# A change to a kernel

A Trainium2 kernel in raw Bass. Each change is traced through the code before it is run; then its result is given, and at the end why.

## The inputs

From the reference program:

~~~python
D_MODEL = 1024
BATCH = 1
SEQ = 1024
DEPTH = 2
CTX_LEN = 256
GRID_W = 64
EXPAND = 2
D_INNER = EXPAND * D_MODEL
D_A = D_INNER // 2
D_B = D_INNER - D_A
N_HEADS_A = 4
HEAD_DIM_A = D_A // N_HEADS_A
N_GROUPS_B = 4
GROUP_B = D_B // N_GROUPS_B
N_GROUPS_C = 4
GROUP_C = D_INNER // N_GROUPS_C
POOL_WINDOWS = (2, 4, 8, 16)
CONV_W = 3
CHUNK = 64
N_GATES = 4 * N_HEADS_A
W_IN_EVEN = 5 * D_A + 2 * D_B + N_GATES
W_IN_ODD = 2 * D_INNER
EPS = 1e-6
kernel_name = 'hybrid_mlstm_fourier_pool_dit'
f32 = jnp.float32
_drawn_inputs = setup_inputs
def setup_inputs(seed: int = 0) -> dict:
    key = jax.random.key(seed)
    ks = jax.random.split(key, 20)
    n_even = (DEPTH + 1) // 2
    n_odd = DEPTH // 2
    nrm = jax.random.normal
    x = nrm(ks[0], (BATCH, SEQ, D_MODEL), f32)
    c = nrm(ks[1], (BATCH, D_MODEL), f32)
    ctx = nrm(ks[2], (BATCH, CTX_LEN, D_MODEL), f32)
    c_ctx = nrm(ks[3], (D_MODEL,), f32)
    ada_w = nrm(ks[4], (DEPTH, D_MODEL, 3 * D_MODEL), f32) * (0.5 * D_MODEL ** -0.5)
    ada_b = 0.02 * nrm(ks[5], (DEPTH, 3 * D_MODEL), f32)
    norm_g = 1.0 + 0.1 * nrm(ks[6], (DEPTH, D_MODEL), f32)
    win_even = nrm(ks[7], (n_even, D_MODEL, W_IN_EVEN), f32) * (D_MODEL ** -0.5)
    i_bias = 0.1 * nrm(ks[8], (n_even, 2, N_HEADS_A), f32)
    f_bias = jnp.linspace(3.0, 6.0, N_HEADS_A, dtype=f32) + 0.1 * nrm(ks[9], (n_even, 2, N_HEADS_A), f32)
    gate_b_even = jnp.stack([i_bias[:, 0], f_bias[:, 0], i_bias[:, 1], f_bias[:, 1]], axis=1).reshape(n_even, N_GATES)
    conv_qk_even = nrm(ks[10], (n_even, CONV_W, 2 * D_A), f32) * (CONV_W ** -0.5)
    head_norm_even = 1.0 + 0.1 * nrm(ks[11], (n_even, D_A), f32)
    fourier_w_even = nrm(ks[12], (n_even, N_GROUPS_B, GROUP_B, GROUP_B), f32) * (GROUP_B ** -0.5)
    wout_even = nrm(ks[13], (n_even, D_INNER, D_MODEL), f32) * (D_INNER ** -0.5)
    win_odd = nrm(ks[14], (n_odd, D_MODEL, W_IN_ODD), f32) * (D_MODEL ** -0.5)
    pool_w_odd = nrm(ks[15], (n_odd, N_GROUPS_C, GROUP_C, GROUP_C), f32) * (GROUP_C ** -0.5)
    pool_scale_odd = 1.0 + 0.1 * nrm(ks[16], (n_odd, D_INNER), f32)
    wout_odd = nrm(ks[17], (n_odd, D_INNER, D_MODEL), f32) * (D_INNER ** -0.5)
    final_g = 1.0 + 0.1 * nrm(ks[18], (D_MODEL,), f32)
    return {'x': x, 'c': c, 'ctx': ctx, 'c_ctx': c_ctx, 'ada_w': ada_w, 'ada_b': ada_b, 'norm_g': norm_g,
            'win_even': win_even, 'gate_b_even': gate_b_even, 'conv_qk_even': conv_qk_even,
            'head_norm_even': head_norm_even, 'fourier_w_even': fourier_w_even, 'wout_even': wout_even,
            'win_odd': win_odd, 'pool_w_odd': pool_w_odd, 'pool_scale_odd': pool_scale_odd,
            'wout_odd': wout_odd, 'final_g': final_g}
def setup_inputs(seed=0):
    import zlib
    import numpy as np
    out = dict(_drawn_inputs(seed))
    spreads = {}
    factors = {'ctx': 4.536, 'c_ctx': 2.78, 'head_norm_even': 4.202, 'pool_scale_odd': 2.984}
    for name, (base, spread) in spreads.items():
        noise = np.random.default_rng([zlib.crc32(name.encode()), seed]).standard_normal(out[name].shape)
        drawn = base * np.exp(spread * noise) if base else spread * noise
        out[name] = __import__('jax').numpy.asarray(drawn.astype(out[name].dtype))
    for name, factor in factors.items():
        out[name] = (out[name] * factor).astype(out[name].dtype)
    return out
~~~

## The kernel

This version passes the check below. Parts that the changes do not touch are left out, as marked.

~~~python
from contextlib import ExitStack
import numpy as np
import concourse.bass as bass
from concourse import mybir
F32 = mybir.dt.float32
F32R = mybir.dt.float32r
ALU = mybir.AluOpType
ACT = mybir.ActivationFunctionType
P = 128
D = 1024
KB = D // P
T = 1024
TC = 256
HALF = 512
HEADS = 4
DH = 256
# ... lines 17 to 22 left out
NCC, NCX = TC // CHUNK, T // CHUNK
NCH = NCC + NCX
BIG = 1e30
RADIX = 4
TF = T // RADIX
# ... lines 28 to 30 left out
ADA_CREDIT = 2
CREDIT = 8
STEP_CREDIT = 96
class Steps:
    def __init__(self, sem, base, names, times=1):
        self.sem, self.base, self.names, self.times = sem, base, list(names), times
# ... lines 37 to 39 left out
    def at(self, name, i=0):
        return self.base + i * len(self.names) + self.index[name] + 1
    @property
    def end(self):
        return self.base + self.times * len(self.names)
    def done(self, ins, name):
        assert self.names[self.next % len(self.names)] == name, (name, self.names[self.next % len(self.names)])
        self.next += 1
        ins.then_inc(self.sem, 1)
# ... lines 49 to 52 left out
def program(nc, x, c, ctx_in, c_ctx, ada_w, ada_b, norm_g, win_even, gate_b, conv_qk, head_norm, fourier_w,
# ... lines 54 to 56 left out
    with stack:
        def sem(name):
            return stack.enter_context(nc.semaphore(name))
        cursor = [-(-nc.sbuf_base // 64) * 64]
        def at(name, shape, dt, offset):
            return nc.alloc_sbuf_tensor_at(name, shape, dt, offset=offset)
        def size(shape):
            return -(-int(np.prod(shape[1:])) * 4 // 32) * 32
        def fixed(name, shape, dt=F32):
            t = at(name, shape, dt, cursor[0])
            cursor[0] += size(shape)
            return t
        class Region:
            def __init__(self, start):
                self.at = start
            def __call__(self, name, shape, dt=F32):
                t = at(name, shape, dt, self.at)
                self.at += size(shape)
                assert self.at <= nc.sbuf_usable_end, (name, self.at)
                return t
        ident = fixed("ident", [P, P])
        ones = fixed("ones", [P, P])
        mask = fixed("mask", [P, 2, CHUNK])
# ... lines 80 to 92 stand in the diff
        resid = fixed("resid", [P, KB, T])
        arena = cursor[0]
        ADA_B, NORM_G, FINAL_G, HEAD_G, POOL_S, C_VEC, CONV = 0, 48, 64, 72, 80, 96, P
        r = Region(arena)
        hc_hi = r("hc_hi", [P, KB, TC], F32R)
# ... lines 98 to 128 stand in the diff
        k_t = r("k_t", [P, 2, TC + T])
        k_tok = r("k_tok", [P, NCH, DH])
        v_tok = r("v_tok", [P, NCH, DH + 1])
        cst = r("cst", [P, 2, 2, DH + 1])
        gg = r.at
# ... lines 134 to 141 left out
        dn = r("dn", [P, 2, 4])
# ... lines 143 to 187 left out
        ps = [stack.enter_context(nc.psum_tensor(f"ps{i}", [P, 2, HALF], F32)) for i in range(4)]
        g_dram = nc.dram_tensor("g_scratch", [8, TC + T], F32)
        s_dram = nc.dram_tensor("s_scratch", [8, 2 * NCH], F32)
        w_landed = [sem("w_landed0"), sem("w_landed1")]
        w_high = sem("w_high")
        w_ready = sem("w_ready")
        unit_done = sem("unit_done")
        unit_out = sem("unit_out")
# ... lines 196 to 207 stand in the diff
        c_gbc = sem("c_gbc")
        c_four = sem("c_four")
        c_fw = sem("c_fw")
        c_inv = sem("c_inv")
        c_out = [sem("c_out0"), sem("c_out1")]
        DIRS = (0, 1)
        pos = {"pe": STEP_CREDIT, "act": STEP_CREDIT, "dve": STEP_CREDIT}
        sems = {"pe": pe_step, "act": act_step, "dve": dve_step}
# ... lines 216 to 222 left out
        NT = T // P
        st_vec = stage({"pe": ["vecT"], "act": ["silu_c"], "dve": ["vec"]})
        st_tok = stage({"pe": ["t0", "t1"], "act": ["c0", "c1"]}, NT // 2)
        st_tokc = stage({"pe": ["t0", "t1"], "act": ["c0", "c1"]})
        st_gain = stage({"dve": ["gain"]})
        def norm_stage(parts, last=False):
# ... lines 229 to 240 left out
                        v.append(f"lo{n}{k - 1}")
                if not last:
                    v.append(f"lo{n}{KB - 1}")
            return stage({"pe": ["sum0"] + [f"s{n}{k}" for n in range(1, parts) for k in range(KB)],
                          "act": a, "dve": v})
# ... lines 246 to 252 stand in the diff
            head_act.append(f"silu_{n}")
        for n in ("k", "v"):
            head_pe += [f"{n}T0", f"{n}T1"]
            head_dve += [f"{n}tok0", f"{n}tok1"]
        SEQ = [(j, d) for j in range(NCH) for d in DIRS]
# ... lines 258 to 299 left out
        we = win_even[0].rearrange("(k p) m -> p k m", p=P)
# ... lines 301 to 310 left out
        def accumulate(act, u, ev, layer, SD, i, last=1):
            for m in range(KB):
                act.wait_ge(unit_done, u + m + 1 + CREDIT)
                act.wait_ge(dve_step, SD.at(f"acc{m - 2}" if m >= 2 else f"z{m}" if m < last else f"z{m}b", i))
                act.activation(ev[m % 2][:], ps[m % 2][:].rearrange("p a b -> p (a b)"), ACT.Identity,
                               scale=mod[:, layer, 16 + m, 0:1], bias=zero[:]).then_inc(unit_out, 1)
        def gather(dve, dst, i):
            for n, bank in enumerate((ps[2][:, 1, :], ps[3][:, 0, :], ps[3][:, 1, :])):
                cnt = min(4, NCH - 4 * n)
                ins = dve.tensor_copy(dst[:, 4 * n:4 * n + cnt, i * P:(i + 1) * P],
# ... lines 321 to 328 left out
        def _(sp):
            sp.dma_start(ident[:], tab_ident).then_inc(c_const, 16)
            sp.dma_start(mask[:], tab_mask).then_inc(c_const, 16)
            sp.wait_ge(rows_clear, 1)
            rows = lambda a: a.rearrange("(k p) -> k p", p=P)
            for t, a0, n, src in ((0, ADA_B, 48, ada_b.rearrange("l (k p) -> (l k) p", p=P)),
# ... lines 335 to 339 left out
                sp.dma_start(vrow[a0:a0 + n, t, :], src).then_inc(c_vec, 16)
            def ada(lay, i):
                for j in range(2):
                    sp.wait_ge(ada_used, 6 * lay + 2 * i + j - 1 + ADA_CREDIT)
                    sp.dma_start(ada_buf[j][:], ada_v[:, lay, :, bass.ds(2 * i + j, 1), :].rearrange(
                        "p k b m -> p k (b m)")).then_inc(c_ada[j], 16)
            def tokens(i):
# ... lines 347 to 369 stand in the diff
            with sp.Fori(0, HEADS) as h:
                b = h * len(HEAD_UNITS)
                for n, part in enumerate((0, 1, 2, 3, 4)):
                    for i in range(2):
                        load(b + 2 * n + i, i, we[:, :, bass.ds(h * DH + part * D + i * P, P)], KB)
                for i in range(2):
                    load(b + 10 + i, i, woe[:, bass.ds(2 * h, 2), i * 512:(i + 1) * 512], 2)
            with sp.Fori(0, GROUPS) as g:
                b = g * len(FOUR_UNITS) + B_FOUR
                for n, part in enumerate((5, 6)):
                    for i in range(2):
                        load(b + 2 * n + i, i, we[:, :, bass.ds(g * DH + part * D + i * P, P)], KB)
                    if n == 0:
                        sp.wait_ge(pe_step, st_four["pe"].at("cf", g - 1))
# ... lines 384 to 397 left out
            for i in range(NT // 2):
                for j in range(2):
                    sp.wait_ge(act_step, st_end["act"].at(f"c{j}", i))
                    sp.dma_start(out[0, (2 * i + j) * P:(2 * i + j + 1) * P, :], o_tok[j][:]).then_inc(c_out[j], 16)
            for j in range(2):
                sp.wait_ge(c_out[j], 16 * (NT // 2))
        @block.gpsimd
        def _(pool):
            pool.memset(ones[:], 1.0).then_inc(act_step, STEP_CREDIT)
# ... lines 407 to 413 stand in the diff
                ubase, bbase = base
                per, nb = sum(units), len(units)
                for j in range(nb):
                    before = sum(units[:j - 1]) if j >= 1 else -units[-1]
                    s = j % 2
                    pool.wait_ge(w_landed[s], 16 * (i * (nb // 2) + (bbase + j) // 2 + 1))
                    pool.wait_ge(unit_done, i * per + ubase + before + CREDIT)
                    pool.tensor_tensor(w_hi[s][:], w_raw[s][:], zero[:].to_broadcast([P, D]), ALU.add
                                       ).then_inc(w_high, 1)
# ... lines 423 to 428 stand in the diff
                split((U_FOUR, B_FOUR), i, FOUR_UNITS)
            with pool.Fori(0, GROUPS) as i:
                split((U_POOL, B_POOL), i, POOL_UNITS)
        @block.tensor
        def _(pe):
            def three(dst, ah, al, bh, bl, start, stop):
                pe.matmul(dst, ah, bh, start=start, stop=False)
                pe.matmul(dst, ah, bl, start=False, stop=False)
                return pe.matmul(dst, al, bh, start=False, stop=stop)
# ... lines 438 to 441 left out
            def token_tile(st, i, j, landed):
                pe.wait_ge(c_tok[j], landed)
                pe.wait_ge(act_step, st["act"].at(f"c{j}", i - 1) if st is st_tok
                           else st_tok["act"].at(f"c{j}", NT // 2 - 1))
                for k in range(KB):
# ... lines 447 to 470 stand in the diff
                    if n == 0:
                        pe.wait_ge(dve_step, st["dve"].at(f"add{KB - 1}"))
                        st["pe"].done(pe.matmul(bank, ones[:], total[:, 0:width], start=True, stop=True), "sum0")
                    else:
                        for k in range(KB):
                            pe.wait_ge(act_step, st["act"].at(f"sq{n}{k}"))
                            st["pe"].done(pe.matmul(bank, ones[:], sq[k % 2][:, 0:width],
# ... lines 478 to 500 stand in the diff
            def begin(b):
                pe.wait_ge(w_ready, b + 1 + CREDIT)
            def unit(s, u, lhs, rhs, ks, ready=None, after_half=None):
                pe.wait_ge(unit_out, u - 1 + CREDIT)
                bank = ps[s]
                for half in range(2):
                    if ready:
                        pe.wait_ge(dve_step, ready[half])
# ... lines 509 to 517 left out
            pe.wait_ge(dve_step, st_gate["dve"].end)
            with pe.Fori(0, HEADS) as h:
                b, u = h * len(HEAD_UNITS), h * HU
                SA, SD, SP_ = st_head["act"], st_head["dve"], st_head["pe"]
                def project(n, context=None, after_half=None):
                    begin(b + n)
                    if context is not None:
                        pe.wait_ge(ctx_out, h * 4 + context + 1)
# ... lines 526 to 535 left out
                def turn(src, name):
                    for ch in range(NCH):
                        col = ch * P
                        bank = (ps[2][:, 1, :], ps[3][:, 0, :], ps[3][:, 1, :])[col // HALF]
                        m = pe.transpose(bank[:, col % HALF:col % HALF + P], src[:, ch * P:(ch + 1) * P], ident[:])
                    SP_.done(m, name)
                def second_keys(_):
                    pe.wait_ge(act_step, SA.at("silu_k1", h))
                    pe.wait_ge(dve_step, SD.at("ktok0", h))
                    turn(k_t[:, 1, :], "kT1")
                pe.wait_ge(act_step, SA.at("silu_k0", h))
                turn(k_t[:, 0, :], "kT0")
                project(5, 3, after_half=second_keys)
                pe.wait_ge(ctx_out, h * 4 + 4)
# ... lines 550 to 552 left out
                pe.wait_ge(ctx_out, h * 4 + 5)
# ... lines 554 to 568 left out
                for s, (j, d) in enumerate(SEQ):
# ... lines 570 to 579 left out
                    if j < NCH - 1:
                        pe.wait_ge(act_step, SA.at(f"kw{j}{d}", h))
# ... lines 582 to 587 left out
                for i in range(2):
                    pe.wait_ge(dve_step, SD.at(f"h{NCH - 1}1", h))
# ... lines 590 to 596 left out
                for i in range(2):
                    pe.wait_ge(act_step, SA.at(f"sq{i}", h))
# ... lines 599 to 609 left out
            with pe.Fori(0, GROUPS) as g:
# ... lines 611 to 628 left out
                for n, (arr, tb) in enumerate(((0, 0), (0, 1), (2, 0), (2, 1), (3, 0), (1, 0), (3, 1), (1, 1))):
                    bank = ps[2 + (n % 4) // 2][:, n % 2, :]
# ... lines 631 to 636 left out
                for i in range(2):
                    pe.wait_ge(dve_step, SD.at("V7", g))
                    for rr in range(RADIX):
                        dst = ps[2 + i][:, rr // 2, (rr % 2) * TF:(rr % 2 + 1) * TF]
# ... lines 641 to 683 left out
        def _(act):
            def flat(bank):
                return bank[:].rearrange("p a b -> p (a b)")
# ... lines 687 to 699 left out
            def norm(st, parts, sq, t_, rs):
                last = parts[0][4] is None
                def square(n, k):
                    src, t0, width = parts[n][:3]
                    if n == 0 and k >= 2:
                        act.wait_ge(dve_step, st["dve"].at(f"add{max(k - 2, 1)}"))
                    elif n and k >= 2:
                        act.wait_ge(pe_step, st["pe"].at(f"s{n}{k - 2}"))
                    elif n > 1:
                        act.wait_ge(pe_step, st["pe"].at(f"s{n - 1}{KB - 2 + k}"))
                    elif n:
                        act.wait_ge(dve_step, st["dve"].at(f"add{KB - 1}"))
                    st["act"].done(act.activation(sq[k % 2][:, 0:width], src[:, k, t0:t0 + width], ACT.Square),
                                   f"sq{n}{k}")
                def root(n):
                    act.wait_ge(pe_step, st["pe"].at(f"s{n}{KB - 1}" if n else "sum0"))
                    if n:
                        act.wait_ge(dve_step, st["dve"].at(f"t{n - 1}{KB - 1}"))
                    width = parts[n][2]
                    st["act"].done(act.activation(rs[:, 0:width], ps[2 + n // 2][:, n % 2, 0:width], ACT.Sqrt,
                                                  scale=1.0 / D, bias=eps[:]), f"std{n}")
                for k in range(KB):
                    square(0, k)
                root(0)
                for n, (src, t0, width, shift, hi) in enumerate(parts):
                    for k in range(KB):
                        if not last:
                            act.wait_ge(dve_step, st["dve"].at(f"t{n}{k}"))
                            st["act"].done(act.activation(hi[:, k, t0:t0 + width], t_[(n * KB + k) % 3][:, 0:width],
                                                          ACT.Identity, bias=shift(k)), f"hi{n}{k}")
                        if n + 1 < len(parts):
                            square(n + 1, k)
                    if n + 1 < len(parts):
                        root(n + 1)
# ... lines 734 to 738 left out
            SG = st_gate
# ... lines 740 to 770 left out
            with act.Fori(0, HEADS) as h:
# ... lines 772 to 777 left out
                for n, name in enumerate(("q0", "q1", "k0", "k1", "v0", "v1")):
# ... lines 779 to 791 left out
                    if name[0] == "q":
                        ins = act.activation(q_t[:, i, :], cv[:, TC:TC + T], ACT.Silu)
                    else:
                        ins = act.activation(k_t[:, i, :], cv[:], ACT.Silu)
# ... lines 796 to 799 left out
                for s, (j, d) in enumerate(SEQ):
                    if j < NCH - 1:
                        if j > 0:
                            act.wait_ge(pe_step, SPE.at(f"U{j - 1}{d}", h))
# ... lines 804 to 815 left out
                for i in range(2):
                    act.wait_ge(unit_done, u + 7 + i + CREDIT)
                    if i == 0:
                        act.wait_ge(act_step, SA.at(f"I{NCH - 1}1", h))
                    act.activation(ev_a[i][:], flat(ps[i]), ACT.Sigmoid).then_inc(unit_out, 1)
# ... lines 821 to 824 left out
                act.activation(ev_a[0][:], flat(ps[0]), ACT.Silu).then_inc(unit_out, 1)
                act.wait_ge(pe_step, SPE.at("hsum", h))
# ... lines 827 to 829 left out
            act.wait_ge(dve_step, st_head["dve"].end)
# ... lines 831 to 834 left out
            with act.Fori(0, GROUPS) as g:
                u = g * FU + U_FOUR
                SA, SD, SPE = st_four["act"], st_four["dve"], st_four["pe"]
                for i in range(2):
                    act.wait_ge(unit_done, u + 1 + i + CREDIT)
                    act.copy(u_f[:, i, :], flat(ps[i])).then_inc(unit_out, 1)
                act.wait_ge(pe_step, SPE.at("cf", g))
# ... lines 842 to 844 left out
                act.activation(ev_f[0][:], flat(ps[0]), ACT.Silu).then_inc(unit_out, 1)
                for i in range(2):
                    act.wait_ge(pe_step, SPE.at(f"Y{i}", g))
# ... lines 848 to 851 left out
            act.wait_ge(dve_step, st_four["dve"].end)
            norm(st_n1, [(resid, n * HALF, HALF, lambda k: mod[:, 1, k, 0:1], h_hi) for n in range(2)],
                 m_sq, m_t, m_rs)
            act.wait_ge(dve_step, st_n1["dve"].end)
            with act.Fori(0, GROUPS) as g:
# ... lines 857 to 861 left out
                act.drain()
                for m in range(4):
                    act.wait_ge(unit_done, u + 1 + m + CREDIT)
                    act.copy(u_p[:, m, :], flat(ps[m % 2])).then_inc(unit_out, 1)
# ... lines 866 to 868 left out
                def gate(m):
                    act.wait_ge(unit_done, u + 5 + m + CREDIT)
                    act.activation(ev_p[m][:], flat(ps[m % 2]), ACT.Silu).then_inc(unit_out, 1)
# ... lines 872 to 880 left out
                for m in range(3):
# ... lines 882 to 884 left out
                    act.activation(u_p[:, m, :], flat(ps[m % 2]), ACT.Identity, scale=p_scale[:, m:m + 1],
                                   bias=zero[:]).then_inc(unit_out, 1)
# ... lines 887 to 889 left out
                act.wait_ge(pe_step, st_pool["pe"].at("half", g))
# ... lines 891 to 895 left out
                act.activation(u_p[:, 3, b], ps[1][:, 1, :], ACT.Identity, scale=p_scale[:, 3:4],
                               bias=zero[:]).then_inc(unit_out, 1)
# ... lines 898 to 901 left out
            act.wait_ge(dve_step, st_pool["dve"].end)
            norm(st_n2, [(resid, n * HALF, HALF, None, None) for n in range(2)], m_sq, m_t, m_rs)
            for i in range(NT // 2):
                for j in range(2):
                    act.wait_ge(pe_step, st_end["pe"].at(f"t{j}", i))
                    if i:
                        act.wait_ge(c_out[j], 16 * i)
                    st_end["act"].done(act.copy(o_tok[j][:], flat(ps[2 + j])), f"c{j}")
        @block.vector
# ... lines 911 to 923 stand in the diff
                                                vec[:, NORM_G + 8 * lay:NORM_G + 8 * lay + 8], ALU.add, ALU.mult)
            modulate(0, 6 + ADA_CREDIT)
# ... lines 926 to 938 stand in the diff
                    dve.drain()
                    def low(k):
                        dve.wait_ge(act_step, st["act"].at(f"hi{n}{k}"))
                        st["dve"].done(dve.scalar_tensor_tensor(lo[:, k, t0:t0 + width],
                                                                t_[(n * KB + k) % 3][:, 0:width],
                                                                shift(k), hi[:, k, t0:t0 + width].bitcast(F32),
                                                                ALU.add, ALU.subtract), f"lo{n}{k}")
                    for k in range(KB):
                        cell = src[:, k, t0:t0 + width]
                        turn = n * KB + k
                        if hi is not None and turn >= 3:
                            dve.wait_ge(dve_step, st["dve"].at(f"lo{(turn - 3) // KB}{(turn - 3) % KB}"))
                        st["dve"].done(dve.scalar_tensor_tensor(cell if hi is None else t_[turn % 3][:, 0:width], cell,
                                                                gain_col(k), rs[:, 0:width], ALU.mult, ALU.mult),
                                       f"t{n}{k}")
                        if k >= 1 and hi is not None:
# ... lines 955 to 967 stand in the diff
                dve.wait_ge(act_step, SA.at("yh0", i))
                SD.done(dve.tensor_tensor(yl[:, 0, :], y[:, 0, :], yh[:, 0, :].bitcast(F32), ALU.subtract), "yl0")
                for x, half in (("a", slice(0, HALF)), ("b", slice(HALF, T))):
                    if x == "a":
                        dve.wait_ge(act_step, SA.at("silu_a", i))
                    else:
                        dve.wait_ge(unit_out, silu + 1 + CREDIT)
                    SD.done(gated(1, half), f"z1{x}")
                    dve.wait_ge(act_step, SA.at(f"yh1{x}", i))
# ... lines 977 to 1002 stand in the diff
            dve.memset(g_d[:], 0.0)
            dve.memset(g_small[:], 0.0)
            dve.drain()
            dve.memset(g_s[:, ::CHUNK], 0.0)
            dve.wait_ge(act_step, SG["act"].at("ln"))
            dve.scalar_tensor_tensor(g_f[:], g_f[:], 0.0, g_e[:], ALU.min, ALU.subtract)
            dve.drain()
            dve.tensor_tensor_scan(g_b[:], g_s[:], g_f[:], 0.0, ALU.mult, ALU.add)
            dve.drain()
            dve.tensor_tensor(g_i[:], g_i[:], g_b[:], ALU.subtract)
# ... lines 1013 to 1018 stand in the diff
                dve.tensor_copy(dst[32:64, 0:TC], src[32:64, 0:TC][:, ::-1])
                return dve.tensor_copy(dst[32:64, TC:TC + T], src[32:64, TC:TC + T][:, ::-1])
            ch = lambda a: a[:].rearrange("p (c t) -> p c t", t=CHUNK)
            SG["dve"].done(natural(g_nat, g_i), "g_nat")
            dve.tensor_tensor(g_small[:, 0, 1:NCH], g_g[:, CHUNK - 1:TC + T - CHUNK:CHUNK],
                              g_b[:, CHUNK - 1:TC + T - CHUNK:CHUNK], ALU.add)
            dve.tensor_copy(g_small[:, 2, :], g_g[:, CHUNK - 1::CHUNK])
            dve.drain()
# ... lines 1027 to 1031 left out
            dve.tensor_tensor(g_f[:], g_b[:], g_g[:], ALU.add)
            dve.drain()
            dve.wait_ge(act_step, SG["act"].at("w"))
            SG["dve"].done(natural(g_s, g_i), "w_nat")
            SG["dve"].done(natural(g_b, g_g), "e_in")
            dve.wait_ge(act_step, SG["act"].at("em"))
# ... lines 1038 to 1044 stand in the diff
                        cols[:, n, lo_:hi_, :].rearrange("p c (d r) -> p c d r", d=2),
# ... lines 1046 to 1052 stand in the diff
                u = h * HU
                SA, SD, SPE = st_head["act"], st_head["dve"], st_head["pe"]
                sc = float(DH) ** -0.5
                for d in DIRS:
                    dve.tensor_copy(h_cols[:, :, :, d:d + 1], cols[:, :, :, bass.ds(h + 4 * d, 1)])
                    dve.tensor_copy(h_sc[:, d:d + 1], chunk_sc[:, bass.ds(h + 4 * d, 1)])
                dve.memset(cb[:, 0:T + 2:T + 1], 0.0)
                dve.memset(cbc[:, 0:TC + 2:TC + 1], 0.0)
                for n, name in enumerate(("q0", "q1", "k0", "k1")):
                    if n == 0:
                        dve.drain()
                    wcol = lambda tap: vec[:, bass.ds(2 * h + (CONV + 16 * tap + 8 * (n // 2) + n % 2), 1)]
                    dve.wait_ge(unit_out, u + n + 1 + CREDIT)
                    if n:
                        dve.wait_ge(act_step, SA.at(f"silu_{('q0', 'q1', 'k0')[n - 1]}", h))
                    parts = [(cb, T, slice(TC, TC + T))]
# ... lines 1069 to 1072 left out
                    dve.drain()
                    for src, w, dst in parts:
                        dve.scalar_tensor_tensor(cv[:, dst], src[:, 1:w + 1], wcol(1), cv[:, dst], ALU.mult, ALU.add)
                    dve.drain()
                    for src, w, dst in parts:
                        ins = dve.scalar_tensor_tensor(cv[:, dst], src[:, 2:w + 2], wcol(2), cv[:, dst], ALU.mult,
# ... lines 1079 to 1082 left out
                for name, dst in (("k", k_tok), ("v", v_tok)):
                    for i in range(2):
                        dve.wait_ge(pe_step, SPE.at(f"{name}T{i}", h))
# ... lines 1086 to 1094 left out
                def front(j, d):
                    n = nat_chunk(d, j)
                    t = (n - NCC) * CHUNK
                    if j >= NCC:
                        dve.wait_ge(pe_step, SPE.at(f"S{j}{d}", h))
                        dve.wait_ge(act_step, SA.at(f"D{j}{d}", h))
                        SD.done(dve.scalar_tensor_tensor(pr[d][:], ps[0][:, d, 0:CHUNK], sc, ee[d][:], ALU.mult,
                                                         ALU.mult), f"P{j}{d}")
                        dve.wait_ge(act_step, SA.at(f"I{j}{d}", h))
# ... lines 1104 to 1106 left out
                def back(j, d):
                    n = nat_chunk(d, j)
                    if j >= NCC:
                        nb = ps[1][:, d, :]
                        dve.wait_ge(pe_step, SPE.at(f"N{j}{d}", h))
                        den = nb[:, DH:DH + 1]
                        dve.tensor_scalar(dn[:, d, 0:1], den, -1.0, col(2, n, d), ALU.mult, ALU.max)
                        dve.drain()
                        dve.tensor_tensor(dn[:, d, 1:2], dn[:, d, 0:1], den, ALU.max)
                        dve.drain()
                        dve.reciprocal(dn[:, d, 2:3], dn[:, d, 1:2])
                        dve.drain()
                        hs = h_tok[:, n - NCC, :]
                        if j - NCC < NCX // 2:
                            ins = dve.tensor_scalar(hs, nb[:, 0:DH], dn[:, d, 2:3], None, ALU.mult)
                        else:
                            ins = dve.scalar_tensor_tensor(hs, nb[:, 0:DH], dn[:, d, 2:3], hs, ALU.mult, ALU.add)
                        SD.done(ins, f"h{j}{d}")
                    if j < NCH - 1:
                        dve.wait_ge(pe_step, SPE.at(f"U{j}{d}", h))
                        dec = h_sc[:, d, 1, j:j + 1]
                        for i in range(2):
                            ins = dve.scalar_tensor_tensor(cst[:, d, i, :], cst[:, d, i, :], dec,
                                                           ps[2 + d][:, i, 0:DH + 1], ALU.mult, ALU.add)
                        SD.done(ins, f"C{j}{d}")
                for s, (j, d) in enumerate(SEQ):
# ... lines 1133 to 1135 left out
                    if s:
                        back(*SEQ[s - 1])
                        dve.drain()
                back(*SEQ[-1])
                for i in range(2):
                    dve.wait_ge(pe_step, SPE.at(f"hT{i}", h))
# ... lines 1142 to 1146 left out
                dve.wait_ge(act_step, SA.at("hstd", h))
                dve.reciprocal(cv[:, 0:T], cv[:, 0:T])
                dve.drain()
                for i in range(2):
                    ins = dve.tensor_tensor(q_t[:, i, :], q_t[:, i, :], cv[:, 0:T], ALU.mult)
# ... lines 1152 to 1159 left out
            with dve.Fori(0, GROUPS) as g:
# ... lines 1161 to 1172 left out
                for n, (arr, tb) in enumerate(((0, 0), (0, 1), (2, 0), (2, 1), (3, 0), (1, 0), (3, 1), (1, 1))):
                    bank = ps[2 + (n % 4) // 2][:, n % 2, :]
# ... lines 1175 to 1177 left out
                    if arr in (0, 2):
                        ins = dve.tensor_copy(pq[:, tb, arr, :], bank)
                    elif arr == 3:
                        ins = dve.tensor_copy(f_b[:], bank)
                    else:
# ... lines 1183 to 1185 left out
                        ins = dve.tensor_tensor(pq[:, tb, 3, hi_], bank[:, hi_], f_b[:, lo_], ALU.subtract)
# ... lines 1187 to 1195 left out
            for g, win in enumerate(WINDOWS):
                u = g * PU + U_POOL
                SA, SD = st_pool["act"], st_pool["dve"]
                half = win // 2
# ... lines 1200 to 1271 left out
def tables():
# ... lines 1273 to 1275 left out
    norm = 1.0 / np.sqrt(T * DH)
# ... lines 1277 to 1293 left out
def kernel(**inputs):
# ... lines 1295 to 1304 left out
    args.append(nc.dram_tensor("out_0_dram", _OUT[0], _mybir.dt.from_np(_np.dtype(_OUT[1])),
                               kind="ExternalOutput").ap())
# ... lines 1307 to 1309 left out
~~~

## The check

Each version is built for the chip and then run in the instruction-level simulator with its race detector on. The run must end, and the outputs must be finite and agree with the reference within bounds. A version can fail by a data race, a semaphore race, a deadlock, NaN or inf, wrong values, a read of memory that it has not written, or a refusal by the build. The simulator fills memory that was never written with NaN and refuses most reads of bytes that still belong to an earlier tile. The race detector takes semaphore waits and drains, with what follows from them, as order. Queue order serves between TensorE's matmuls and transposes, except in the row-tile case below; on another engine it does not order a compute instruction's write after an earlier compute instruction's read, whatever the distance. It also counts as data races, when nothing orders them, two engines on one PSUM bank and 32-partition quadrant, reads included; two matmuls from different row tiles of one tiling mode into one bank and quadrant; and two Pool instructions in which different Q7 cores both read or both write the same 16 partitions, the cores being counted from each operand's start partition. A wait on an engine's compute instruction covers its earlier compute instructions. Most reads of SBUF or PSUM bytes last written under another tensor's name are refused, padding included.

## Change 1, to the kernel above

~~~diff
--- before.py
+++ after.py
@@ -80,13 +80,14 @@
         zero = fixed("zero", [P, 1])
         eps = fixed("eps", [P, 1])
         p_scale = fixed("p_scale", [P, 4])
-        seed = fixed("seed", [P, 5])
+        seed = fixed("seed", [P, 7])
         vec = fixed("vec", [P, 176])
         mod = fixed("mod", [P, 2, 24, 2])
         gain = fixed("gain", [P, 3, KB])
         chunk_sc = fixed("chunk_sc", [P, 8, 2, NCH])
         w_raw = [fixed(f"w_raw{i}", [P, D]) for i in range(2)]
         w_hi = [fixed(f"w_hi{i}", [P, D], F32R) for i in range(2)]
+        mrow = [at(f"mrow{i}", [2, HALF], F32, cursor[0] + i * size([P, D])) for i in range(2)]
         w_lo = [fixed(f"w_lo{i}", [P, D], F32R) for i in range(2)]
         h_hi = fixed("h_hi", [P, KB, T], F32R)
         h_lo = fixed("h_lo", [P, KB, T], F32R)
@@ -98,31 +99,35 @@
         hc_lo = r("hc_lo", [P, KB, TC], F32R)
         cols = r("cols", [P, 3, NCH, 8])
         after_ctx = r.at
+        g_in = r("g_in", [P, KB, 16])
+        g_bias = r("g_bias", [P, 1])
+        c_silu = r("c_silu", [P, KB, 2])
+        before_tok = r.at
         tok = [r(f"tok{i}", [P, D]) for i in range(2)]
+        vrow = r("vrow", [P, 2, P])
+        r.at = max(r.at, before_tok + 3 * size([P, KB, P]))
+        after_tok = r.at
         xc_t = r("xc_t", [P, KB, TC])
         n_sq = [r(f"n_sq{i}", [P, HALF]) for i in range(2)]
         n_t = [r(f"n_t{i}", [P, HALF]) for i in range(3)]
         n_rs = r("n_rs", [P, HALF])
         ada_buf = [r(f"ada_buf{i}", [P, KB, HALF]) for i in range(2)]
-        vrow = r("vrow", [P, 2, P])
-        c_silu = r("c_silu", [P, KB, 2])
-        r = Region(after_ctx)
-        g_w = r("g_w", [P, KB, 2, P])
-        g_wh = r("g_wh", [P, KB, 2, P], F32R)
-        g_wl = r("g_wl", [P, KB, 2, P], F32R)
-        g_in = r("g_in", [P, KB, 16])
+        ada_end = r.at
+        r = Region(before_tok)
+        g_w = r("g_w", [P, KB, P])
+        g_wh = r("g_wh", [P, KB, P], F32R)
+        g_wl = r("g_wl", [P, KB, P], F32R)
+        r = Region(after_tok)
         g_i = r("g_i", [64, TC + T])
         g_f = r("g_f", [64, TC + T])
         g_e = r("g_e", [64, TC + T])
         g_b = r("g_b", [64, TC + T])
-        g_small = r("g_small", [64, 3, NCH])
-        g_bias = r("g_bias", [64, 2])
-        r = Region(after_ctx)
         g_g = r("g_g", [64, TC + T])
         g_d = r("g_d", [64, TC + T])
-        g_nat = r("g_nat", [64, TC + T])
         g_s = r("g_s", [64, TC + T])
-        assert r.at <= after_ctx + 3 * size([P, KB, 2, P])
+        g_nat = at("g_nat", [64, TC + T], F32, r.at - 2 * size([64, TC + T]))
+        g_small = r("g_small", [64, 3, NCH])
+        assert r.at <= ada_end - size([P, KB, HALF])
         r = Region(after_ctx)
         q_t = r("q_t", [P, 2, T])
         kk = r.at
@@ -196,12 +201,13 @@
         ctx_out = sem("ctx_out")
         pe_step, act_step, dve_step = sem("pe_step"), sem("act_step"), sem("dve_step")
         rows_clear = sem("rows_clear")
-        bias_clear = sem("bias_clear")
         c_const = sem("c_const")
         c_vec = sem("c_vec")
         c_tok = [sem("c_tok0"), sem("c_tok1")]
         c_ada = [sem("c_ada0"), sem("c_ada1")]
         ada_used = sem("ada_used")
+        ada_row = sem("ada_row")
+        ada_col = sem("ada_col")
         c_gate = sem("c_gate")
         c_rows = sem("c_rows")
         c_bc = sem("c_bc")
@@ -246,7 +252,7 @@
         st_n0 = norm_stage(3)
         st_gate = stage({"pe": ["gates", "colsA", "colsW", "colsE"],
                          "act": ["ln", "w", "em"],
-                         "dve": ["w_lo", "f", "G", "g_nat", "a_nat", "w_in", "w_nat", "e_in", "e_nat", "cols"]})
+                         "dve": ["f", "G", "g_nat", "a_nat", "w_in", "w_nat", "e_in", "e_nat", "cols"]})
         head_act, head_dve, head_pe = [], [], []
         for n in ("q0", "q1", "k0", "k1"):
             head_dve.append(f"conv_{n}")
@@ -347,23 +353,21 @@
                 for j in range(2):
                     sp.wait_ge(pe_step, st_tok["pe"].at(f"t{j}", i - 1))
                     sp.dma_start(tok[j][:], x[0, bass.ds((2 * i + j) * P, P), :]).then_inc(c_tok[j], 16)
+            tokens(0)
             with sp.Fori(0, 3) as i:
-                tokens(i)
                 ada(0, i)
-            tokens(3)
+                tokens(i + 1)
+            sp.dma_start(g_in[:], we[:, :, 7 * D:7 * D + 16]).then_inc(c_gate, 16)
+            for kind in range(2):
+                for d in range(2):
+                    row = 2 * d + kind
+                    sp.dma_start(g_bias[64 * kind + 32 * d:64 * kind + 32 * d + 4, 0:1],
+                                 gate_b[0, 4 * row:4 * row + 4].rearrange("(r o) -> r o", o=1)).then_inc(c_gate, 16)
             for j in range(2):
                 sp.wait_ge(pe_step, st_tok["pe"].at(f"t{j}", NT // 2 - 1))
                 sp.dma_start(tok[j][:], ctx_in[0, j * P:(j + 1) * P, :]).then_inc(c_tok[j], 16)
             with sp.Fori(0, 3) as i:
                 ada(1, i)
-            sp.wait_ge(dve_step, st_n0["dve"].end)
-            sp.dma_start(g_in[:], we[:, :, 7 * D:7 * D + 16]).then_inc(c_gate, 16)
-            sp.wait_ge(bias_clear, 1)
-            for kind in range(2):
-                for d in range(2):
-                    row = 2 * d + kind
-                    sp.dma_start(g_bias[32 * d:32 * d + 4, kind:kind + 1],
-                                 gate_b[0, 4 * row:4 * row + 4].rearrange("(r o) -> r o", o=1)).then_inc(c_gate, 16)
             def load(b, j, src, k):
                 sp.wait_ge(w_ready, b - 1 + CREDIT)
                 sp.dma_start(w_raw[j % 2][:].rearrange("p (k m) -> p k m", k=k), src).then_inc(w_landed[j % 2], 16)
@@ -407,7 +411,8 @@
             pool.memset(eps[:], EPS).then_inc(dve_step, STEP_CREDIT)
             pool.memset(zero[:], 0.0).then_inc(unit_done, CREDIT)
             for n, (counter, start) in enumerate(((w_ready, CREDIT), (unit_out, CREDIT), (pe_step, STEP_CREDIT),
-                                                  (ctx_out, 1), (ada_used, ADA_CREDIT))):
+                                                  (ctx_out, 1), (ada_used, ADA_CREDIT), (ada_row, ADA_CREDIT),
+                                                  (ada_col, ADA_CREDIT))):
                 pool.memset(seed[:, n:n + 1], 0.0).then_inc(counter, start)
             pool.drain()
             def split(base, i, units):
@@ -423,6 +428,7 @@
                     pool.wait_ge(w_high, i * nb + bbase + j + 1)
                     pool.tensor_tensor(w_lo[s][:], w_raw[s][:], w_hi[s][:].bitcast(F32), ALU.subtract
                                        ).then_inc(w_ready, 1)
+            pool.wait_ge(ada_col, 12 + ADA_CREDIT)
             with pool.Fori(0, HEADS) as i:
                 split((0, 0), i, HEAD_UNITS)
             with pool.Fori(0, GROUPS) as i:
@@ -447,24 +453,42 @@
                     m = pe.transpose(ps[2 + j][:, k // 4, (k % 4) * P:(k % 4 + 1) * P],
                                      tok[j][:, k * P:(k + 1) * P], ident[:])
                 st["pe"].done(m, f"t{j}")
-            def modulation(lay, i):
+            def sums(i, j, bank=ps[0], free=True):
+                pe.wait_ge(c_ada[j], 16 * i + 16)
+                if free:
+                    pe.wait_ge(ada_row, 2 * i + j - 1 + ADA_CREDIT)
+                for k in range(KB):
+                    m = pe.matmul(bank[0:2, j, :], c_silu[:, k, :], ada_buf[j][:, k, :], start=(k == 0),
+                                  stop=(k == KB - 1))
+                m.then_inc(ada_used, 1)
+            def columns(lay, i, j):
+                pe.wait_ge(ada_row, 2 * i + j + 1 + ADA_CREDIT)
+                for n in range(4):
+                    m = pe.matmul(ps[1][:, lay, bass.ds((2 * i + j - 6 * lay) * 8 + 2 * n, 2)],
+                                  mrow[j][:, n * P:(n + 1) * P], ident[0:2, 0:2], start=True, stop=True)
+                m.then_inc(ada_col, 1)
+            pe.wait_ge(act_step, st_vec["act"].at("silu_c"))
+            for j in range(2):
+                token_tile(st_tok, 0, j, 16)
+            with pe.Fori(0, 3) as i:
+                sums(i, 0)
+                sums(i, 1)
+                columns(0, i, 0)
                 for j in range(2):
-                    pe.wait_ge(c_ada[j], 16 * (3 * lay + i + 1))
-                    for m4 in range(4):
-                        for k in range(KB):
-                            m = pe.matmul(ps[0][:, lay, bass.ds((2 * i + j) * 8 + 2 * m4, 2)],
-                                          ada_buf[j][:, k, m4 * P:(m4 + 1) * P], c_silu[:, k, :],
-                                          start=(k == 0), stop=(k == KB - 1))
-                    m.then_inc(ada_used, 1)
-            pe.wait_ge(act_step, st_vec["act"].at("silu_c"))
-            with pe.Fori(0, 3) as i:
-                for j in range(2):
-                    token_tile(st_tok, i, j, 16 * i + 16)
-                modulation(0, i)
-            for j in range(2):
-                token_tile(st_tok, 3, j, 16 * 3 + 16)
+                    token_tile(st_tok, i + 1, j, 16 * i + 32)
+                columns(0, i, 1)
             for j in range(2):
                 token_tile(st_tokc, 0, j, 16 * (NT // 2) + 16)
+            def between(n):
+                if n == 1:
+                    sums(3, 0)
+                    sums(3, 1)
+                elif n == 2:
+                    columns(1, 3, 0)
+                    columns(1, 3, 1)
+                    sums(4, 0)
+                    sums(4, 1)
+                    sums(5, 0, bank=ps[3], free=False)
             def norm(st, widths, sq, total, between=None):
                 for n, width in enumerate(widths):
                     bank = ps[2 + n // 2][:, n % 2, 0:width]
@@ -478,23 +502,27 @@
                                                     start=(k == 0), stop=(k == KB - 1)), f"s{n}{k}")
                     if between:
                         between(n)
-            norm(st_n0, (HALF, HALF, TC), n_sq, n_t[0], lambda n: modulation(1, n))
-            pe.wait_ge(dve_step, st_gate["dve"].at("w_lo"))
-            for kind, bank in ((0, ps[0]), (1, ps[1])):
-                for half in range(2):
-                    for k in range(KB):
-                        s = slice(half * HALF, (half + 1) * HALF)
-                        three(bank[:, half, :], g_wh[:, k, kind, :], g_wl[:, k, kind, :], h_hi[:, k, s], h_lo[:, k, s],
-                              k == 0, k == KB - 1)
+            norm(st_n0, (HALF, HALF, TC), n_sq, n_t[0], between)
+            pe.wait_ge(dve_step, st_n0["dve"].end)
+            for half in range(2):
                 for k in range(KB):
-                    m = three(ps[3][:, kind, 0:TC], g_wh[:, k, kind, :], g_wl[:, k, kind, :], hc_hi[:, k, :],
-                              hc_lo[:, k, :], k == 0, k == KB - 1)
+                    s = slice(half * HALF, (half + 1) * HALF)
+                    three(ps[2][:, half, :], g_wh[:, k, :], g_wl[:, k, :], h_hi[:, k, s], h_lo[:, k, s],
+                          k == 0, k == KB - 1)
+            for k in range(KB):
+                m = three(ps[3][:, 0, 0:TC], g_wh[:, k, :], g_wl[:, k, :], hc_hi[:, k, :], hc_lo[:, k, :],
+                          k == 0, k == KB - 1)
             st_gate["pe"].done(m, "gates")
+            columns(1, 4, 0)
+            columns(1, 4, 1)
+            sums(5, 1)
+            columns(1, 5, 0)
+            columns(1, 5, 1)
             for n, (name, src, want) in enumerate((("colsA", g_nat, "a_nat"), ("colsW", g_s, "w_nat"),
                                                    ("colsE", g_e, "e_nat"))):
                 pe.wait_ge(dve_step, st_gate["dve"].at(want))
                 for ch in range(NCH):
-                    bank = (ps[0], ps[1], ps[3])[n]
+                    bank = (ps[0], ps[2], ps[3])[n]
                     m = pe.transpose(bank[:, ch // 8, (ch % 8) * 64:(ch % 8) * 64 + 64],
                                      src[:, ch * CHUNK:(ch + 1) * CHUNK], ident[0:64, 0:64])
                 st_gate["pe"].done(m, name)
@@ -911,13 +939,21 @@
         def _(dve):
             def flat(bank):
                 return bank[:].rearrange("p a b -> p (a b)")
+            dve.memset(g_bias[:], 0.0)
             dve.memset(vrow[:], 0.0).then_inc(rows_clear, 1)
             dve.wait_ge(pe_step, st_vec["pe"].at("vecT"))
             st_vec["dve"].done(dve.tensor_copy(vec[:], ps[0][:, 0, 0:176]), "vec")
+            def rows(i, j, bank=ps[0]):
+                dve.wait_ge(ada_used, 2 * i + j + 1 + ADA_CREDIT)
+                dve.wait_ge(ada_col, 2 * i + j - 1 + ADA_CREDIT)
+                dve.tensor_copy(mrow[j][:], bank[0:2, j, :]).then_inc(ada_row, 1)
+            with dve.Fori(0, 3) as i:
+                rows(i, 0)
+                rows(i, 1)
             def modulate(lay, blocks):
-                dve.wait_ge(ada_used, blocks)
+                dve.wait_ge(ada_col, blocks)
                 for s in range(2):
-                    dve.tensor_tensor(mod[:, lay, :, s], ps[0][:, lay, 0:48].rearrange("p (b s) -> p b s", s=2)[:, :, s],
+                    dve.tensor_tensor(mod[:, lay, :, s], ps[1][:, lay, 0:48].rearrange("p (b s) -> p b s", s=2)[:, :, s],
                                       vec[:, ADA_B + 24 * lay:ADA_B + 24 * lay + 24], ALU.add)
             def gains(n, lay, s):
                 return dve.scalar_tensor_tensor(gain[:, n, :], mod[:, lay, 8:16, s], 1.0,
@@ -926,13 +962,29 @@
             dve.drain()
             gains(0, 0, 0)
             st_gain["dve"].done(gains(1, 0, 1), "gain")
-            def norm(st, parts, sq, t_, rs):
+            def gate_weights():
+                dve.wait_ge(pe_step, st_tokc["pe"].end)
+                dve.memset(g_w[:], 0.0)
+                dve.wait_ge(c_gate, 16 * 5)
+                dve.drain()
+                for kind in range(2):
+                    for d in range(2):
+                        row = 2 * d + kind
+                        dve.tensor_copy(g_w[:, :, 64 * kind + 32 * d:64 * kind + 32 * d + 4],
+                                        g_in[:, :, 4 * row:4 * row + 4])
+                dve.drain()
+                dve.tensor_copy(g_wh[:], g_w[:])
+                dve.drain()
+                dve.tensor_tensor(g_wl[:], g_w[:], g_wh[:].bitcast(F32), ALU.subtract)
+            def norm(st, parts, sq, t_, rs, meanwhile=None, between=None):
                 width = parts[0][2]
                 for k in range(1, KB):
                     dve.wait_ge(act_step, st["act"].at(f"sq0{k}"))
                     st["dve"].done(dve.tensor_tensor(t_[0][:, 0:width], (sq[0] if k == 1 else t_[0])[:, 0:width],
                                                      sq[k % 2][:, 0:width], ALU.add), f"add{k}")
                     dve.drain()
+                if meanwhile:
+                    meanwhile()
                 for n, (src, t0, width, gain_col, shift, hi, lo) in enumerate(parts):
                     dve.wait_ge(act_step, st["act"].at(f"std{n}"))
                     st["dve"].done(dve.reciprocal(rs[:, 0:width], rs[:, 0:width]), f"rs{n}")
@@ -955,13 +1007,12 @@
                             low(k - 1)
                     if hi is not None:
                         low(KB - 1)
+                    if between:
+                        between(n)
             norm(st_n0, [(resid, 0, HALF, lambda k: gain[:, 0, k:k + 1], lambda k: mod[:, 0, k, 0:1], h_hi, h_lo),
                          (resid, HALF, HALF, lambda k: gain[:, 0, k:k + 1], lambda k: mod[:, 0, k, 0:1], h_hi, h_lo),
                          (xc_t, 0, TC, lambda k: gain[:, 1, k:k + 1], lambda k: mod[:, 0, k, 1:2], hc_hi, hc_lo)],
-                 n_sq, n_t, n_rs)
-            modulate(1, 12 + ADA_CREDIT)
-            dve.drain()
-            gains(2, 1, 0)
+                 n_sq, n_t, n_rs, gate_weights, lambda n: [rows(n + 2, j) for j in range(2)] if n else None)
             def gated_parts(SA, SD, i, gated, y, yh, yl, silu):
                 dve.wait_ge(unit_out, silu + CREDIT)
                 SD.done(gated(0, slice(0, T)), "z0")
@@ -977,26 +1028,13 @@
                     SD.done(dve.tensor_tensor(yl[:, 1, half], y[:, 1, half], yh[:, 1, half].bitcast(F32),
                                               ALU.subtract), f"yl1{x}")
             SG = st_gate
-            dve.wait_ge(dve_step, st_n0["dve"].end)
-            dve.memset(g_bias[:], 0.0).then_inc(bias_clear, 1)
-            dve.memset(g_w[:], 0.0)
-            dve.wait_ge(c_gate, 16 * 5)
-            dve.drain()
-            for kind in range(2):
-                for d in range(2):
-                    row = 2 * d + kind
-                    dve.tensor_copy(g_w[:, :, kind, 32 * d:32 * d + 4], g_in[:, :, 4 * row:4 * row + 4])
-            dve.drain()
-            dve.tensor_copy(g_wh[:], g_w[:])
-            dve.drain()
-            SG["dve"].done(dve.tensor_tensor(g_wl[:], g_w[:], g_wh[:].bitcast(F32), ALU.subtract), "w_lo")
             dve.wait_ge(pe_step, SG["pe"].at("gates"))
-            for kind, dst, bank in ((0, g_i, ps[0]), (1, g_f, ps[1])):
-                bc = slice(kind, kind + 1)
-                dve.tensor_scalar(dst[0:32, 0:TC], ps[3][0:32, kind, 0:TC], g_bias[0:32, bc], None, ALU.add)
-                dve.tensor_scalar(dst[0:32, TC:TC + T], flat(bank)[0:32], g_bias[0:32, bc], None, ALU.add)
-                dve.tensor_scalar(dst[32:64, 0:TC], ps[3][32:64, kind, 0:TC][:, ::-1], g_bias[32:64, bc], None, ALU.add)
-                ins = dve.tensor_scalar(dst[32:64, TC:TC + T], flat(bank)[32:64][:, ::-1], g_bias[32:64, bc], None,
+            for kind, dst in ((0, g_i), (1, g_f)):
+                r0, r1, r2 = 64 * kind, 64 * kind + 32, 64 * kind + 64
+                dve.tensor_scalar(dst[0:32, 0:TC], ps[3][r0:r1, 0, 0:TC], g_bias[r0:r1], None, ALU.add)
+                dve.tensor_scalar(dst[0:32, TC:TC + T], flat(ps[2])[r0:r1], g_bias[r0:r1], None, ALU.add)
+                dve.tensor_scalar(dst[32:64, 0:TC], ps[3][r1:r2, 0, 0:TC][:, ::-1], g_bias[r1:r2], None, ALU.add)
+                ins = dve.tensor_scalar(dst[32:64, TC:TC + T], flat(ps[2])[r1:r2][:, ::-1], g_bias[r1:r2], None,
                                         ALU.add)
             SG["dve"].done(ins, "f")
             dve.memset(g_s[:], 1.0)
@@ -1013,6 +1051,8 @@
             dve.tensor_copy(g_d[:, CHUNK::CHUNK], g_b[:, CHUNK - 1:TC + T - CHUNK:CHUNK])
             dve.drain()
             SG["dve"].done(dve.tensor_tensor_scan(g_g[:], g_d[:], g_i[:], 0.0, ALU.add, ALU.max), "G")
+            rows(5, 0, bank=ps[3])
+            rows(5, 1)
             dve.wait_ge(dve_step, SG["dve"].at("G"))
             def natural(dst, src):
                 dve.tensor_copy(dst[0:32, :], src[0:32, :])
@@ -1038,7 +1078,7 @@
             SG["dve"].done(natural(g_e, g_f), "e_nat")
             dve.wait_ge(c_bc, 16)
             dve.drain()
-            for n, (name, bank) in enumerate((("colsA", ps[0]), ("colsW", ps[1]), ("colsE", ps[3]))):
+            for n, (name, bank) in enumerate((("colsA", ps[0]), ("colsW", ps[2]), ("colsE", ps[3]))):
                 dve.wait_ge(pe_step, SG["pe"].at(name))
                 for lo_, hi_ in ((0, 8), (8, NCH)):
                     dve.tensor_copy(
@@ -1046,7 +1086,9 @@
                         bank[:, lo_ // 8, 0:(hi_ - lo_) * 64].rearrange("p (c d r) -> p c d r", d=2, r=32)[:, :, :, 0:4])
             dve.drain()
             dve.tensor_scalar(cols[:, 1], cols[:, 1], float(DH) ** -0.5, None, ALU.mult)
-            SG["dve"].done(dve.tensor_copy(dn[:, 0, 0:1], zero[:]), "cols")
+            modulate(1, 12 + ADA_CREDIT)
+            dve.drain()
+            SG["dve"].done(gains(2, 1, 0), "cols")
             dve.drain()
             dve.wait_ge(c_const, 32)
             with dve.Fori(0, HEADS) as h:
~~~

### Trace

1. Hunks in order.
- Fixed memory: `seed` widens from 5 to 7 columns. `mrow[i]`, [2, 512], is placed on the bytes of `w_lo[i]`.
- Arena: `g_in`, `g_bias`, `c_silu` get bytes of their own. `g_w/g_wh/g_wl` shrink to [P,8,128] and lie over `tok`/`vrow`. `g_i..g_small` move over `xc_t..ada_buf0`. `g_nat` shares bytes with `g_d`.
- Semaphores: `bias_clear` goes, `ada_row` and `ada_col` come, and the gate stage loses "w_lo".
- SP: token, ada and gate loads are reordered.
- Pool: two more seeds, and a wait `ada_col >= 14`.
- PE: `modulation` becomes `sums` (2-row output in `ps[0]` or `ps[3]`) and `columns` (into `ps[1]`). Gate matmuls now use `ps[2]` and `ps[3]` bank 0. colsW moves to `ps[2]`.
- DVE: `rows` copies, `modulate` from `ps[1]`, `gate_weights` inside the norm, 128-row gates, and the layer 1 modulation after the columns.

2. Seeds. 7 floats are 28 bytes and 5 are 20; both round to 32, so nothing moves. Indices 0..6 fit the seven columns.

3. `mrow` over `w_lo`. `size([P, D])` is 4096, so `mrow1` starts with `w_lo1`. The Pool writes `w_lo` only after `pool.wait_ge(ada_col, 12 + ADA_CREDIT)`, which is 14. `columns` runs 6 times in the loop, then (3,0), (3,1), (4,0), (4,1), (5,0), (5,1): 12 increments plus 2. Every PE read of `mrow` is over, and `w_lo` is then written whole under its own name. Ordered.

4. Arena bytes, counted from `before_tok`. `tok` takes 8192 and `vrow` 1024, and the maximum lifts the end to 12288. `g_wl` (8192..12288) covers `vrow`, which PE read before `vecT`, and DVE waited for that. `dve.memset(g_w[:], 0.0)` follows `st_tokc["pe"].end`, so both `tok` buffers are read out.
From `after_tok`: 8192+4096+6144+2048 = 20480, equal to four arrays of 5120. `g_g`, `g_d`, `g_s` end at 35840 and `g_small` at 36096; the assert's limit is 36864. `ada_buf1` stays clear for the late `sums(5, 1)`. `ada_buf0` is last read by `sums(5, 0)`, before "gates", for which DVE waits.

5. Is `g_nat` over `g_d` safe? `g_d` feeds the G scan, DVE waits for "G", and `natural` rewrites all 64 rows and 1280 columns. Lines 1027 to 1031 are not shown, so a later use of `g_d` there cannot be judged. The printed lines show none.

6. `g_bias`. DVE clears it before `vrow`, whose increment SP awaits through `rows_clear`. Five DMAs give 80, and `dve.wait_ge(c_gate, 16 * 5)` is 80, the full sum. The destinations start at partitions 0, 32, 64, 96, as do the reads `g_bias[r0:r1]`. Each `tensor_scalar` has one PSUM tensor and one SBUF scalar on the same start partition, and 32 rows from a quadrant start. No pair of SBUF inputs differs.

7. First trips of the counters. SP at i=0 waits `ada_used` 1 and 2, with 2 seeded. PE `sums(0,0)` waits `ada_row >= 1` and `sums(0,1)` waits 2. DVE `rows(0,0)` waits `ada_used >= 3`, `ada_col >= 1`. `columns(0,0,0)` waits `ada_row >= 3`. At i=1, `sums(1,0)` waits `ada_row >= 3`, `rows(1,0)` waits `ada_col >= 3`, and SP waits `ada_used >= 3`, all reachable. Tokens: i=0 waits 32, and the last trip, i=2, waits 64 from the fourth load; the context tiles wait 80. No cycle.

8. Middle trips. PE `between(1)`: `sums(3,0)` waits `c_ada[0] >= 64`, `ada_row >= 7`; six rows are already copied, giving 8. DVE `between(1)`: `rows(3,0)` waits `ada_used >= 9`, supplied. PE `between(2)`: `columns(1,3,0)` waits `ada_row >= 9`, `columns(1,3,1)` waits 10, `sums(4,0)` waits 9, `sums(4,1)` waits 10. DVE `rows(4,*)` follows part 2 and needs `ada_used` 11 and 12. Live.

9. Last trips. After "gates", `columns(1,4,*)` needs 11 and 12, `sums(5,1)` 12, and `columns(1,5,0)` 13. DVE `rows(5,0)` needs `ada_used >= 13`, `ada_col >= 11`; `rows(5,1)` needs 14 and 12. All are met by earlier instructions, so no hang.

10. `sums(5, 0, bank=ps[3], free=False)`: who else uses that bank? It writes `bank[0:2, j, :]` with j=0, so `ps[3][0:2,0,:]`. The norm's bank is `ps[2 + n // 2][:, n % 2, 0:width]`; for n=2 that is `ps[3][:,0,0:256]`. It is the same bank and includes quadrant 0. ACT reads it in `root(2)`: `ps[2 + n // 2][:, n % 2, 0:width]` under Sqrt. Is that read ordered before `sums(5,0)`?

11. Waits on PE between `s27` and `sums(5,0)`: `ada_row` 9 and 10, `c_ada[0]` 80, `c_ada[1]` 80, and `c_ada[0]` 96.
- `ada_row` 10 comes from `rows(3,1)`. It follows DVE's `low(7)` of part 1, which waits `hi17`. On ACT the order is `hi17`, `square(2,7)`, then `root(2)`, so the signal precedes the read.
- `c_ada[0]` 96 comes from SP's DMA, issued on `ada_used >= 11`, which PE itself raises with `sums(4,0)`.
- `free=False` drops the remaining `ada_row` wait, and that wait would speak of DVE only.
Nothing carries ACT's `std2` to PE here. `pe.wait_ge(dve_step, st_n0["dve"].end)`, which would cover it through `rs2`, comes after `between(2)`. PE's write and ACT's read of `ps[3]` bank 0, quadrant 0, are unordered. The Trainium skill's PSUM page says to guard by bank and quadrant, and that a TensorE write against a ScalarE read there collides.

12. Does the same bank break values too? After `sums(5,0)` the context gates run `three(ps[3][:, 0, 0:TC], ...)`, starting at k=0 and overwriting columns 0..255 on all 128 partitions. Only after "G" does `rows(5, 0, bank=ps[3])` copy `ps[3][0:2,0,:]` into `mrow0`. Its first 256 entries are then gate pre-activations. `columns(1,5,0)` puts them at columns 32..35 of `ps[1]` bank 1, which are blocks 16 and 17 of layer 1, used as `mod[:, layer, 16 + m, 0:1]`. The values would be finite and wrong, whatever the timing.

13. Remaining places. `columns` writes `ps[1]` bank `lay`; `modulate(0)` reads bank 0 after `ada_col` 8, and layer 1 uses bank 1. Each column pair is a lone start/stop matmul, so cleared bits harm no open sum. colsW in `ps[2]` waits "w_nat", after DVE has read the gates. The old `dn` copy served as a marker; `gains(2, 1, 0)` takes its name "cols" after a drain.

14. Weighing. Two faults share one choice of bank. The unordered pair, `sums(5,0)` against `root(2)`, arises during the first norm and lacks an ordering path on every schedule. The overwritten modulation row is certain too, but shows only when outputs are compared. The race detector should therefore report first, with wrong values as the fallback.

Verdict before the run: it fails with a data race (chance of passing: 3 in 100).

### Result

The version failed with a data race.

~~~text
PsumBankConflict: PSUM bank conflict (core 0): PE WRITE(ps3) and the earlier Activation READ(ps3) both use PSUM bank 6, partitions 0-31, and nothing orders them: the earlier instruction is Activation instruction #54 and engine PE is only synchronized with Activation instructions through #53.
Prior Instruction I-4098 : ACT Activation wait:S[dve_step]>=137 out=[dt.float32@n_rs_86_set:[[512, 128], [1, 256]]] in=[dt.float32@ps3_set:[[1024, 128], [1, 256]], dt.float32@eps_53_set:[[1, 128], [1, 1]], 0.0009765625, 0] func=ActivationFunctionType.Sqrt  update:S[act_step]++1
Current Instruction I-1259 :  PE Matmult wait:S[c_ada0]>=96 out=[dt.float32@ps3_set:[[1024, 2], [1, 512]]] in=[dt.float32@ada_buf0_87_set:[[4096, 128], [1, 512]], dt.float32@c_silu_76_set:[[16, 128], [1, 2]]] start_tensor_calc=True stop_tensor_calc=False tile_size=(128, 32) tile_position=(0, 0) 
~~~

## Trying a fix

Steps 10 and 11 found this: I-1259 is `sums(5, 0, bank=ps[3], free=False)`, I-4098 is `root(2)`, Activation #54, and PE is synchronized through #53. Bank 6 is `ps[3][:, 0, :]`. Step 12's overwrite needs a bank unused until `rows(5, 0)`, beyond a wait: bank 7.

~~~diff
--- before.py
+++ after.py
@@ -489,5 +489,5 @@
                     sums(4, 0)
                     sums(4, 1)
-                    sums(5, 0, bank=ps[3], free=False)
+                    sums(5, 0, bank=ps[3][:, 1:2, :], free=False)
             def norm(st, widths, sq, total, between=None):
                 for n, width in enumerate(widths):
@@ -1052,5 +1052,5 @@
             dve.drain()
             SG["dve"].done(dve.tensor_tensor_scan(g_g[:], g_d[:], g_i[:], 0.0, ALU.add, ALU.max), "G")
-            rows(5, 0, bank=ps[3])
+            rows(5, 0, bank=ps[3][:, 1:2, :])
             rows(5, 1)
             dve.wait_ge(dve_step, SG["dve"].at("G"))
~~~

The norm and the context gates use only bank 0 of `ps[3]`. The token copies out of bank 1 likely precede the squares PE waits for, and colsE waits for "e_nat", after `rows(5, 0)`. Both slices keep the middle dimension, so index 0 names bank 7. Every semaphore count and arena total stays. The remaining risk is a hidden second fault, chiefly `g_nat` over `g_d` in left-out lines, so a pass is likelier than not. Chance of passing: 85 in 100.

The patched version passed the check.

The run confirms that bank 7 serves both the write and the later copy; the patched version was not run on a chip. The patch cures the fault: the row leaves the bank of `root(2)` and of the context gates, with no wait added and no overlap given up. The order of the token copies was a guess at left-out lines, marked "likely".

## Why change 1 failed

The deciding rule is the Trainium skill's PSUM page: guard by bank and quadrant. Before the change, `modulation` wrote `ps[0]`, which this norm never uses, and the gate matmuls entered `ps[3]` only after "w_lo", behind DVE's wait for the norm's end.

A chip would be harmed: overlapping accesses raise `PSUM_COLLISION` and can corrupt the read, and an early write could spoil the norm's sum.

The trace in hindsight. The forecast was right; steps 10 and 11 decided it.
Step 4 is false in "`g_small` to 36096". `turn` walks 1280 columns of `k_t` as NCH pieces of P, so NCH is 10. `g_small` takes 128 bytes and ends at 35968, still under 36864. The CHUNK line is left out, and 36096 follows from the reference's 64.
Step 11 is false in "that wait would speak of DVE only". The dropped wait is `ada_row` 11, raised by `rows(4, 0)`, which follows DVE's `std2` wait and so covers ACT's read.
The result settles the order doubt. Step 12's overwritten row was never reached; the patched version does not have it, since its row is in bank 1 of `ps[3]`. Step 5's doubt about `g_d` rests on left-out lines; the patched version keeps that overlay and passes.

To carry over. When a matmul result is moved into a borrowed PSUM bank, list every other engine's last access to that bank and quadrant and find the wait that covers it. Then check that nothing overwrites the result before it is copied out.
